# A change to a kernel

A Trainium2 kernel in raw Bass. Each change is traced through the code before it is run; then its result is given, and at the end why.

## The inputs

From the reference program:

~~~python
D_MODEL = 1024
BATCH = 1
SEQ = 512
DEPTH = 1
DEC_BATCH = 8
DEC_SEQ = 16
PAST_LEN = 128
CHUNK = 64
Q_BLOCK = 128
N_MIXERS = 2
SB_HEADS = 16
SB_HEAD_DIM = D_MODEL // SB_HEADS
RW_HEAD_DIM = 64
RW_HEADS = D_MODEL // RW_HEAD_DIM
DECAY_LORA = 64
AAA_LORA = 64
GATE_LORA = 160
N_EXPERTS = 16
N_GROUPS = 4
EXPERTS_PER_GROUP = N_EXPERTS // N_GROUPS
TOP_K = 2
D_EXPERT = 512
NORM_EPS = 1e-6
LNX_EPS = 64e-5
kernel_name = 'hybrid_stickbreak_rwkv7_grouped_moe_stream_step'
_drawn_inputs = setup_inputs
def setup_inputs(seed: int = 0) -> dict:
    key = jax.random.key(seed)
    ks = iter(jax.random.split(key, 48))
    f32 = jnp.float32
    nrm = lambda shape, scale: jax.random.normal(next(ks), shape, f32) * scale
    D = D_MODEL
    return {
        'x_prompt': nrm((BATCH, SEQ, D), 1.0),
        'x_sample': nrm((DEC_BATCH, DEC_SEQ, D), 1.0),
        'cache_sb_k': nrm((DEC_BATCH, PAST_LEN, SB_HEADS, SB_HEAD_DIM), 1.0),
        'cache_sb_v': nrm((DEC_BATCH, PAST_LEN, SB_HEADS, SB_HEAD_DIM), 1.0),
        'state_rw_wkv': nrm((DEC_BATCH, RW_HEADS, RW_HEAD_DIM, RW_HEAD_DIM), 0.5),
        'state_rw_shift': nrm((DEC_BATCH, 1, D), 1.0),
        'c_prompt': nrm((BATCH, D), 1.0),
        'c_sample': nrm((DEC_BATCH, D), 1.0),
        'ada_w': nrm((DEPTH, D, 6 * D), 0.5 * D ** -0.5),
        'ada_b': nrm((DEPTH, 6 * D), 0.02),
        'norm_mix_g': 1.0 + nrm((DEPTH, D), 0.02),
        'norm_ffn_g': 1.0 + nrm((DEPTH, D), 0.02),
        'final_norm_g': 1.0 + nrm((D,), 0.02),
        'sb_w_qkv': nrm((D, 3 * D), D ** -0.5),
        'sb_w_o': nrm((D, D), D ** -0.5),
        'rw_mu': jax.random.uniform(next(ks), (6, D), f32, 0.0, 1.0),
        'rw_w_r': nrm((D, D), D ** -0.5),
        'rw_w_k': nrm((D, D), D ** -0.5),
        'rw_w_v': nrm((D, D), D ** -0.5),
        'rw_w0': jax.random.uniform(next(ks), (D,), f32, -5.0, 0.0),
        'rw_w1': nrm((D, DECAY_LORA), D ** -0.5),
        'rw_w2': nrm((DECAY_LORA, D), 0.5 * DECAY_LORA ** -0.5),
        'rw_a0': nrm((D,), 0.3),
        'rw_a1': nrm((D, AAA_LORA), D ** -0.5),
        'rw_a2': nrm((AAA_LORA, D), 0.5 * AAA_LORA ** -0.5),
        'rw_g1': nrm((D, GATE_LORA), D ** -0.5),
        'rw_g2': nrm((GATE_LORA, D), GATE_LORA ** -0.5),
        'rw_k_k': 0.85 + nrm((D,), 0.02),
        'rw_k_a': 1.0 + nrm((D,), 0.02),
        'rw_r_k': nrm((RW_HEADS, RW_HEAD_DIM), 0.1),
        'rw_lnx_g': 1.0 + nrm((D,), 0.02),
        'rw_lnx_b': nrm((D,), 0.02),
        'rw_w_o': nrm((D, D), D ** -0.5),
        'router_w': nrm((D, N_EXPERTS), D ** -0.5),
        'router_bias': nrm((N_EXPERTS,), 0.01),
        'exp_w_gate': nrm((DEPTH, N_EXPERTS, D, D_EXPERT), D ** -0.5),
        'exp_w_up': nrm((DEPTH, N_EXPERTS, D, D_EXPERT), D ** -0.5),
        'exp_w_down': nrm((DEPTH, N_EXPERTS, D_EXPERT, D), D_EXPERT ** -0.5),
    }
def setup_inputs(seed=0):
    import zlib
    import numpy as np
    out = dict(_drawn_inputs(seed))
    spreads = {}
    factors = {'norm_mix_g': 3.01, 'final_norm_g': 2.883}
    for name, (base, spread) in spreads.items():
        noise = np.random.default_rng([zlib.crc32(name.encode()), seed]).standard_normal(out[name].shape)
        drawn = base * np.exp(spread * noise) if base else spread * noise
        out[name] = __import__('jax').numpy.asarray(drawn.astype(out[name].dtype))
    for name, factor in factors.items():
        out[name] = (out[name] * factor).astype(out[name].dtype)
    return out
~~~

## The kernel

This version passes the check below. Parts that the changes do not touch are left out, as marked.

~~~python
from contextlib import ExitStack
import concourse.bass as bass
from concourse import mybir
F32 = mybir.dt.float32
I32 = mybir.dt.int32
BF16 = mybir.dt.bfloat16
F32R = mybir.dt.float32r
ALU = mybir.AluOpType
ACT = mybir.ActivationFunctionType
AX_X = mybir.AxisListType.X
P = 128
D = 1024
KD = D // P
SEQ = 512
NS = 8
SS = 16
NSAM = NS * SS
PAST = 128
TOK = SEQ + NSAM
NT = TOK // P
NTP = SEQ // P
NC = 1 + NS
H = 16
HD = 64
NPAIR = H // 2
CW = 32
NG4 = P // CW
ADW = 512
BIAS_ROW = CW - 1
NE = 16
NGRP = 4
EPG = NE // NGRP
FE = 512
# ... lines 34 to 39 left out
def build(nc, io, ctx):
    def sb(name, shape, dt=F32, c=ctx):
        return c.enter_context(nc.sbuf_tensor(name, shape, dt))
    def next_place():
        return -(-nc.sbuf_base // 32) * 32
    def sem(name):
        return ctx.enter_context(nc.semaphore(name))
    x_tok = sb("x_tok", [P, NT, D])
    h_T_at = next_place()
    h_T = sb("h_T", [P, KD, TOK])
    ident = sb("ident", [P, P])
# ... lines 51 to 58 left out
    rstd = sb("rstd", [P, NT])
# ... lines 60 to 122 left out
    MAX_SLOTS = NE + 2 * TOK // P - 1
    exp_w = sb("exp_w", [P, 2, 3 * 4096])
    gate2 = sb("gate2", [P, 2, D])
    std2 = sb("std2", [P, NT])
# ... lines 127 to 138 left out
    cmp4 = sb("cmp4", [P, NT * NGRP, EPG, EPG])
    g_score = sb("g_score", [P, NT, NGRP])
    g_rank = sb("g_rank", [P, NT, NGRP])
    tok1 = sb("tok1", [P, NT])
    row_f = sb("row_f", [P, NT, 2])
    row_i = sb("row_i", [P, NT, 2], I32)
    gates12 = sb("gates12", [P, NT, 2])
    slot_iota = sb("slot_iota", [P, MAX_SLOTS + 1], I32)
# ... lines 147 to 152 stand in the diff
    slot_end = sb("slot_end", [P, NE])
    base = sb("base", [P, NE])
    ended = sb("ended", [P, MAX_SLOTS + 1, NE])
    TAB_E, TAB_N = 0, MAX_SLOTS + 1
    TAB_F = TAB_N + 1
    TAB_G = TAB_F + MAX_SLOTS + 1
    TAB_W = TAB_G + MAX_SLOTS + 1
    TAB_L = TAB_W + MAX_SLOTS + 1
    TAB = TAB_L + 1
    slot_f = sb("slot_f", [P, TAB])
    slot_tab = sb("slot_tab", [P, TAB], I32)
    fetch_w = sb("fetch_w", [P, NE - 1])
    sq_tmp = sb("sq_tmp", [P, D])
    tmp = sb("tmp", [P, D])
    phase_r = ExitStack()
    h2_tok = sb("h2_tok", [P, NT, D], c=phase_r)
    gate1 = sb("gate1", [P, 2, D], c=phase_r)
    shift2 = sb("shift2", [P, 2, D], c=phase_r)
    scale2 = sb("scale2", [P, 2, D], c=phase_r)
    phase_r.close()
    x_slot = sb("x_slot", [P, D])
    x_slotT_hi = sb("x_slotT_hi", [P, KD, P], F32R)
    x_slotT_lo = sb("x_slotT_lo", [P, KD, P], F32R)
    sig = sb("sig", [P, FE])
    hid = sb("hid", [P, FE])
    hidT = sb("hidT", [P, KF, P])
    y_slot = sb("y_slot", [P, D])
# ... lines 180 to 189 stand in the diff
    slots_in = nc.dram_tensor("slots_in", [ZIN * (NPAIR - 1) * P, D], F32, kind="Internal").ap()
    slots_out = nc.dram_tensor("slots_out", [(NE + 1 + ZOUT * (NPAIR - 1)) * P, D], F32, kind="Internal").ap()
    slots_in_z = slots_in.rearrange("(p n) (a c) -> p (n a) c", p=P, a=2)
    slots_out_z = slots_out[NE * P:, :].rearrange("(p n) (a c) -> p (n a) c", p=P, a=2)
    def zero_rows(n):
        return zeros[:, :].unsqueeze(1).to_broadcast([P, 2 * n, D // 2])
    z = ctx.enter_context(nc.psum_tensor("z", [P, ZC], F32))
    fill_ps = ctx.enter_context(nc.psum_tensor("fill_ps", [P, 2, 512], F32))
    def zb(b, a=0, e=512):
        return z[:, 512 * b + a:512 * b + e]
    def blocks_of(buf, first, step, n):
        lo = first - first % step
        return buf[:, lo:lo + step * n].rearrange("p (n c) -> p n c", c=step)[:, :, first % step:first % step + P]
    def two_of(buf, first, step):
        return bass.AP(tensor=buf, offset=first, ap=[[ZC, P], [step, 2], [1, P]])
# ... lines 205 to 225 left out
    y_stored = sem("y_stored")
# ... lines 227 to 268 left out
    rows_loaded = sem("rows_loaded")
    exp_loaded = [sem(f"{c}_loaded") for c in ("gate", "up", "down")]
    x_slot_loaded = sem("x_slot_loaded")
    second_loaded = sem("second_loaded")
    y_slot_stored = sem("y_slot_stored")
# ... lines 274 to 276 left out
    gathered = [sem(f"gathered{t}") for t in range(NT)]
# ... lines 278 to 292 left out
    std3_ready = sem("std3_ready")
    h2_ready = sem("h2_ready")
# ... lines 295 to 307 left out
    lo_ready = sem("lo_ready")
    unit_used = sem("unit_used")
    x_hi_ready = sem("x_hi_ready")
    x_slotT_mm = sem("x_slotT_mm")
    x_slotT_kept = sem("x_slotT_kept")
    gate_sig = sem("gate_sig")
    sig_step = sem("sig_step")
    hid_ready = sem("hid_ready")
    hidT_mm = sem("hidT_mm")
# ... lines 317 to 327 stand in the diff
        sp.dma_start(mod_rows[BIAS_ROW:BIAS_ROW + 1, :, :].rearrange("p a n -> p (a n)"),
                     io["ada_b"][0:1, 2 * D:6 * D]).then_inc(bias_loaded, 16)
        sp.wait_ge(o_ready, NPAIR)
        sp.wait_ge(kv_stored, 64 * NPAIR)
        sp.dma_start(g_ffn[:, :], io["norm_ffn_g"].to_broadcast([P, D])).then_inc(rows_loaded, 16)
        sp.wait_ge(consts_b, 12)
        sp.dma_start(router_w[:, :, 0:NE], io["router_w"].rearrange("(k p) e -> p k e", p=P)).then_inc(rows_loaded, 16)
        sp.dma_start(router_b[:, :], io["router_bias"].unsqueeze(0).to_broadcast([P, NE])).then_inc(rows_loaded, 16)
# ... lines 336 to 340 left out
        sp.dma_start(x_slot[:, :], slots_in[0:P, :]).then_inc(x_slot_loaded, 16)
        sp.dma_start(y_slot[:, :], slots_in[P:2 * P, :]).then_inc(second_loaded, 16)
        load_expert(sp, 2, 0, 0, None)
        for i in range(2):
            sp.wait_ge(exp_loaded[i], 16)
            load_expert(sp, i, 1, 1, None)
        sp.wait_ge(x_slotT_mm, 1)
        sp.dma_start(x_slot[:, :], slots_in[2 * P:3 * P, :]).then_inc(x_slot_loaded, 16)
        sp.wait_ge(exp_loaded[2], 16)
# ... lines 350 to 357 left out
        def fetch_over(i, j, fetch, cond):
            sp.wait_ge(exp_loaded[i], 16 * (j + 2))
            sp.nop(nofuse=True)
            load_expert(sp, i, fetch, fetch % 2, cond)
        def load_slot(j):
            sp.wait_ge(x_slotT_mm, j)
            sp.nop(nofuse=True)
            sp.dma_start(x_slot[:, :], slots_in[bass.ds(j * P, P), :]).then_inc(x_slot_loaded, 16)
        def store_slot(j):
            sp.wait_ge(y_slot_kept, j + 2)
            sp.nop(nofuse=True)
            sp.dma_start(slots_out[bass.ds(j * P, P), :], y_slot[:, :]).then_inc(y_slot_stored, 16)
        first = next_of(0)
        sp.wait_ge(lo_ready, RING)
        fetch_over(0, 0, *first)
        sp.wait_ge(lo_ready, 2 * RING)
        fetch_over(1, 0, *first)
        with sp.Fori(1, m + 1) as j:
            before, now = next_of(j - 1), next_of(j)
            sp.wait_ge(lo_ready, (2 * RING) * j + RING)
            fetch_over(0, j, *now)
            load_slot(j + 2)
            sp.wait_ge(lo_ready, (2 * RING) * (j + 1))
            fetch_over(1, j, *now)
            sp.wait_ge(down_ready, j)
            sp.nop(nofuse=True)
# ... lines 384 to 400 stand in the diff
        dst = exp_w[:, bass.ds(b, 1), i * 4096:(i + 1) * 4096].rearrange("p b (k f) -> p b k f", f=(FE, FE, D)[i])
        src = io[("exp_w_gate", "exp_w_up", "exp_w_down")[i]][0].rearrange("e (k p) f -> p e k f", p=P)
        sp.dma_start(dst, src[:, bass.ds(e, 1)], **more).then_inc(exp_loaded[i], 16)
    def raw_unit(b, u):
        return exp_w[:, bass.ds(b, 1), u * UK * FE:(u + 1) * UK * FE]
    def hi_unit(act, b, u):
        act.activation(w_hi[:, u % RING, :].unsqueeze(1), raw_unit(b, u), ACT.Copy).then_inc(hi_ready, 1)
    def lo_unit(dve, b, u):
        dve.tensor_tensor(w_lo[:, u % RING, :].unsqueeze(1), raw_unit(b, u), w_hi[:, u % RING, :].bitcast(F32).unsqueeze(1),
                          ALU.subtract).then_inc(lo_ready, 1)
    def slot_expert(eng, j):
        return eng.value_load(slot_tab[0:1, bass.ds(j, 1)], min_val=0, max_val=NE - 1)
    def slot_fetched(eng, j):
        return eng.value_load(slot_tab[0:1, bass.ds(j + TAB_W, 1)], min_val=16, max_val=16 * (MAX_SLOTS + 2))
    def phase_b_pool(pool):
# ... lines 416 to 421 left out
        pool.memset(cmp4[:, :, :, :], 0.0).then_inc(consts_b, 1)
        pool.iota(slot_iota[:, :], pattern=[[1, MAX_SLOTS + 1]], base=0, channel_multiplier=0).then_inc(consts_b, 1)
        pool.wait_ge(consts_b, 7)
        pool.affine_select(out=before_b[:, :], in_=before_b[:, :], compare_op=ALU.is_gt, fill=0.0, base=0,
                           pattern=[[1, P]], channel_multiplier=-1).then_inc(consts_b, 1)
        for g in range(NG4):
# ... lines 428 to 433 stand in the diff
            for r in range(2):
                pool.indirect_dma_start(out=slots_in[:, :], out_offset=bass.IndirectOffsetOnAxis(ap=row_i[:, t, r:r + 1], axis=0),
# ... lines 436 to 452 stand in the diff
        act.activation(dst, dst, ACT.Sqrt, scale=1.0 / D, bias=eps1[:, 0:1]).then_inc(done, 1)
    def phase_b_act(act):
        for r, dst in ((1, gate1), (3, shift2)):
            act.wait_ge(rows_mm, r + 1)
            act.activation(dst[:, 1, :], pair_ps(r), ACT.Copy).then_inc(rows_kept_act, 1)
        for k in range(NPAIR):
# ... lines 459 to 462 left out
            act.activation(wo_hi[:, k, :], w_o[:, k, D // 2:D], ACT.Copy).then_inc(wo_hi_ready, 1)
        for t in range(NT + 3):
# ... lines 465 to 467 left out
            if t >= 3:
# ... lines 469 to 472 left out
                act.activation(logits_T[:, :], fill_ps[:, 1, 0:P], ACT.Copy).then_inc(route_kept, 1)
# ... lines 474 to 477 left out
        act.wait_ge(exp_loaded[0], 16)
# ... lines 479 to 483 left out
        act.activation(zero_a[:, :], eps1[:, :], ACT.Sigmoid).then_inc(table_set, 1)
        act.wait_ge(table_set, 2)
        act.activation(zero_a[:, :], eps1[:, :], ACT.Copy).then_inc(y_slot_kept, 1)
        act.wait_ge(y_slot_kept, 1)
        def this_up(j):
            b = slot_expert(act, j) % 2
            act.wait_ge(exp_loaded[1], slot_fetched(act, j))
            for u in range(RING):
                act.wait_ge(unit_used, (2 * RING) * j + u + 1)
                hi_unit(act, b, RING + u)
            act.wait_ge(unit_used, (2 * RING) * j + RING)
            act.activation(sig[:, :], zb(0), ACT.Sigmoid).then_inc(gate_sig, 1)
        def next_gate(j):
            b = slot_expert(act, j + 1) % 2
            act.wait_ge(exp_loaded[0], slot_fetched(act, j + 1))
            for u in range(RING):
                act.wait_ge(unit_used, (2 * RING) * j + RING + u + 1)
                hi_unit(act, b, u)
        def keep_y(j):
# ... lines 503 to 508 stand in the diff
            act.wait_ge(table_set, j + 1)
            act.activation(zero_a[:, :], eps1[:, :], ACT.Sigmoid).then_inc(table_set, 1)
            this_up(j)
            next_gate(j)
# ... lines 513 to 528 stand in the diff
        dve.tensor_tensor(wo_lo[:, k, cols], w_o[:, k, cols], wo_hi[:, k, :].bitcast(F32),
                          ALU.subtract).then_inc(wo_lo_ready, 1)
    def keep_rows(dve, rs):
        for r in rs:
            kind, part = r // 2, r % 2
            dve.wait_ge(rows_mm, r + 1)
            if kind == 2:
                dve.wait_ge(rows_loaded, 48)
                dve.scalar_tensor_tensor(out=scale2[:, part, :], in0=pair_ps(r), scalar=1.0, in1=g_ffn[:, :],
                                         op0=ALU.add, op1=ALU.mult).then_inc(rows_kept, 1)
            else:
                dst = {0: gate1, 1: shift2, 3: gate2}[kind]
                dve.tensor_copy(dst[:, part, :], pair_ps(r)).then_inc(rows_kept, 1)
    def add_projected(dve, q):
        c, t = divmod(q, NT)
        cols = slice(c * D // 2, (c + 1) * D // 2)
# ... lines 545 to 550 left out
        dve.tensor_tensor(tmp[:, cols], zb(q % 4), gate1[:, t // NTP, cols], ALU.mult).then_inc(proj_kept, 1)
        dve.wait_ge(proj_kept, q + 1)
        dve.tensor_tensor(x_tok[:, t, cols], x_tok[:, t, cols], tmp[:, cols], ALU.add).then_inc(proj_added, 1)
    def phase_b_dve(dve):
        n_step = [0]
        def step(ins):
            n_step[0] += 1
            ins.then_inc(route_step, 1)
            dve.wait_ge(route_step, n_step[0])
# ... lines 560 to 566 left out
        for t in range(NT + 2):
            if t < NT:
                add_projected(dve, NT + t)
            if 1 <= t <= NT:
# ... lines 571 to 576 left out
                dve.tensor_tensor(h2_tok[:, u, :], h2_tok[:, u, :], shift2[:, part, :], ALU.add).then_inc(h2_ready, 1)
# ... lines 578 to 582 left out
        dve.wait_ge(rows_loaded, 48)
# ... lines 584 to 630 left out
        dve.tensor_copy(row_i[:, :, :], row_f[:, :, :]).then_inc(rows_known, 1)
# ... lines 632 to 644 left out
        step(dve.tensor_copy(slot_f[:, TAB_L:TAB], slot_end[:, NE - 2:NE - 1]))
        step(dve.tensor_reduce(slot_f[:, TAB_W:TAB_L], ended[:, :, 0:NE - 1], AX_X, ALU.add))
        step(dve.tensor_scalar(slot_f[:, TAB_W:TAB_L], slot_f[:, TAB_W:TAB_L], 16.0, None, ALU.add))
        dve.tensor_copy(slot_tab[:, :], slot_f[:, :]).then_inc(slots_known, 1)
        for r, src in ((0, sel), (1, rows)):
            step(dve.tensor_tensor(r_tmp[:, :, :], src[:, :, :], row_f[:, :, r:r + 1].to_broadcast([P, NT, NE]), ALU.is_equal))
            step(dve.tensor_tensor(r_tmp[:, :, :], r_tmp[:, :, :], s_e[:, :, :], ALU.mult))
            step(dve.tensor_reduce(gates12[:, :, r], r_tmp[:, :, :], AX_X, ALU.add))
        dve.wait_ge(slots_known, 1)
        m = dve.value_load(slot_tab[0:1, TAB_N:TAB_N + 1], min_val=NE - 2, max_val=MAX_SLOTS - 2)
        def keep_slotT(j):
            dve.wait_ge(x_slotT_mm, j + 1)
            rows_T = z[:, 2048:3072].rearrange("p (k c) -> p k c", c=P)
            dve.tensor_copy(x_slotT_hi[:, :, :], rows_T).then_inc(x_hi_ready, 1)
# ... lines 659 to 667 stand in the diff
            lo_unit(dve, 0, u)
        dve.wait_ge(scattered, 16 * 2 * NT)
        dve.tensor_copy(zero_f[:, :], eps1[:, :]).then_inc(hid_ready, 1)
        keep_slotT(0)
        def rest_of_up(j, us=range(RING)):
            b = slot_expert(dve, j) % 2
            for u in us:
                dve.wait_ge(hi_ready, (2 * RING) * j + RING + u + 1)
                lo_unit(dve, b, RING + u)
        def keep_hidT(j):
            dve.wait_ge(hidT_mm, j + 1)
            dve.tensor_copy(hidT[:, :, :], fill_ps[:, 0, :].rearrange("p (k c) -> p k c", c=P)).then_inc(hidT_kept, 1)
        def gate_by_sig(j):
            dve.wait_ge(gate_sig, j + 1)
            dve.tensor_tensor(sig[:, :], sig[:, :], zb(0), ALU.mult).then_inc(sig_step, 1)
        def keep_hid(j):
            dve.wait_ge(sig_step, j + 1)
            dve.wait_ge(unit_used, (2 * RING) * (j + 1))
            dve.tensor_tensor(hid[:, :], sig[:, :], zb(1), ALU.mult).then_inc(hid_ready, 1)
        def gated(j):
            gate_by_sig(j)
            b = slot_expert(dve, j + 1) % 2
            for u in range(RING):
                if u == RING // 2:
                    keep_hid(j)
                    keep_slotT(j + 1)
                dve.wait_ge(hi_ready, (2 * RING) * (j + 1) + u + 1)
                lo_unit(dve, b, u)
        rest_of_up(0)
        gated(0)
        with dve.Fori(1, m + 1) as j:
# ... lines 699 to 731 stand in the diff
        def spread(r):
            kind, part = r // 2, r % 2
            for c in range(2):
                j, out = 2 * kind + c, pair_ps(r)[:, 512 * c:512 * c + 512]
                if kind < 3:
                    pe.wait_ge(rows_lo_ready, j + 1)
                    acc(out, sel_tok_r[:, part, :], rows_hi[:, j, :], start=True)
                    mm = acc(out, sel_tok_r[:, part, :], rows_lo[:, j, :], stop=True)
                else:
                    mm = acc(out, sel_tok_r[:, part, :].bitcast(F32), mod_rows[:, j, :], start=True, stop=True)
# ... lines 742 to 770 left out
        def turn_h2(u):
            pe.wait_ge(h2_ready, u + 1)
# ... lines 773 to 809 left out
        for t in range(NT + 1):
            for u in range(min(t, NT - 1) + 1):
                mm = acc(fill_ps[:, 1, NE * t:NE * (t + 1)], before_b[:, :] if u == t else ones_b[:, :],
                         chosen_b[:, u, :], start=(t == 0), stop=(u == min(t, NT - 1)))
        mm.then_inc(places_mm, 1)
        def turn_slot(src):
# ... lines 816 to 822 stand in the diff
        def half_in(j, i, us=range(RING)):
            for u in us:
                pe.wait_ge(lo_ready, (2 * RING) * j + i * RING + u + 1)
                for k in range(UK * u, UK * (u + 1)):
                    cols = slice((k - UK * u) * FE, (k - UK * u + 1) * FE)
                    acc(zb(i), x_slotT_hi[:, k, :], w_hi[:, u, cols], start=(k == 0))
                    acc(zb(i), x_slotT_hi[:, k, :], w_lo[:, u, cols])
                    mm = acc(zb(i), x_slotT_lo[:, k, :], w_hi[:, u, cols], stop=(k == KD - 1))
                mm.then_inc(unit_used, 1)
        def turn_hid(j):
            pe.wait_ge(hid_ready, j + 2)
            for k in range(KF):
                mm = pe.transpose(fill_ps[:, 0, k * P:(k + 1) * P], hid[:, k * P:(k + 1) * P], ident[:, :])
# ... lines 836 to 839 left out
        def out(j):
            b = slot_expert(pe, j) % 2
            pe.wait_ge(exp_loaded[2], slot_fetched(pe, j))
            pe.wait_ge(y_slot_kept, j + 1)
            pe.wait_ge(hidT_kept, j + 1)
# ... lines 845 to 849 left out
            mm.then_inc(down_ready, 1)
        pe.wait_ge(x_slotT_kept, 1)
        pe.wait_ge(hid_ready, 1)
        half_in(0, 0)
        pe.wait_ge(second_loaded, 16)
        turn_slot(y_slot)
        half_in(0, 1)
        with pe.Fori(1, m + 1) as j:
            pe.wait_ge(x_slotT_kept, j + 1)
            pe.wait_ge(hid_ready, j + 1)
            half_in(j, 0)
            turn_hid(j - 1)
            next_slot(j)
            half_in(j, 1)
# ... lines 864 to 891 stand in the diff
    def _(sp):
        sp.dma_start(c_rows[0:1, :], io["c_prompt"]).then_inc(c_loaded, 16)
        sp.dma_start(c_rows[1:NC, :], io["c_sample"]).then_inc(c_loaded, 16)
        sp.dma_start(in_rows[0:6 * KD, :], io["ada_b"].rearrange("o (k p) -> (o k) p", p=P)).then_inc(c_loaded, 16)
        sp.dma_start(in_rows[6 * KD:7 * KD, :], io["norm_mix_g"].rearrange("o (k p) -> (o k) p", p=P)).then_inc(c_loaded, 16)
        sp.dma_start(in_rows[7 * KD:8 * KD, :], io["norm_ffn_g"].rearrange("o (k p) -> (o k) p", p=P)).then_inc(c_loaded, 16)
        sp.dma_start(x_tok[:, 0:NTP, :], xp_v).then_inc(x_loaded, 16)
        sp.dma_start(x_tok[:, NTP, :], xs_v).then_inc(x_loaded, 16)
        for j in range(4):
            sp.dma_start(ada_w[:, j] if j < 3 else ada_w3[:, :, :], ada_v[:, :, j * ADW:(j + 1) * ADW]).then_inc(ada_loaded[j], 16)
        def load_pair(p, first):
            if not first:
                sp.wait_ge(fill_ready, (p - 1) * FILLS + 4)
            for c in range(3):
                sp.dma_start(w_pair[:, c], qkv_v[:, :, bass.ds(p * P + c * D, P)]).then_inc(wqkv_loaded[c], 16)
            if not first:
                sp.wait_ge(fill_ready, (p - 1) * FILLS + 6)
            sp.dma_start(past_k[:, :, :], ck_v[:, :, bass.ds(p * P, P)]).then_inc(past_k_loaded, 16)
        def store_pair(p):
            sp.wait_ge(fill_kept, (p + 1) * FILLS)
            c = bass.ds(p * P, P)
            sp.dma_start(kp_v[:, :, c], k_tok[:, 0:NTP, :]).then_inc(kv_stored, 16)
            sp.dma_start(vp_v[:, :, c], v_tok[:, 0:NTP, :]).then_inc(kv_stored, 16)
            sp.dma_start(ks_v[:, c], k_tok[:, NTP, :]).then_inc(kv_stored, 16)
            sp.dma_start(vs_v[:, c], v_tok[:, NTP, :]).then_inc(kv_stored, 16)
# ... lines 917 to 920 left out
        sp.dma_start(slots_out_z[:, 0:2, :], zero_rows(1)).then_inc(y_slot_stored, 16)
        load_pair(1, False)
        def serve_pair(p, more):
            sp.dma_start(slots_in_z[:, bass.ds(p * 2 * ZIN, 2 * ZIN), :], zero_rows(ZIN)).then_inc(zeros_stored, 16)
            sp.dma_start(slots_out_z[:, bass.ds(p * 2 * ZOUT + 2, 2 * ZOUT), :], zero_rows(ZOUT)).then_inc(zeros_stored, 16)
# ... lines 926 to 929 left out
            sp.dma_start(past_v[:, :, :], cv_v[:, :, bass.ds((p + 1) * P, P)]).then_inc(past_v_loaded, 16)
            sp.wait_ge(ada_mm, p + 5)
            sp.dma_start(ada_w[:, 0], ada_v[:, :, bass.ds((p + 5) * ADW, ADW)]).then_inc(ada_loaded[0], 16)
# ... lines 933 to 940 left out
    def _(pool):
        pool.memset(ident[:, :], 0.0).then_inc(consts_set, 1)
# ... lines 943 to 950 left out
        pool.affine_select(out=ident[:, :], in_=ident[:, :], compare_op=ALU.not_equal, fill=1.0, base=0,
                           pattern=[[-1, P]], channel_multiplier=1).then_inc(consts_set, 1)
        pool.affine_select(out=ntri[:, :], in_=ntri[:, :], compare_op=ALU.is_ge, fill=0.0, base=0,
                           pattern=[[-1, P]], channel_multiplier=1).then_inc(consts_set, 1)
        for g in range(NG4):
            pool.wait_ge(consts_set, 10 + 3 * g)
            pool.affine_select(out=sum_sel[:, :], in_=sum_sel[:, :], compare_op=ALU.not_equal, fill=1.0,
                               base=-CW * g, pattern=[[-1, NC]], channel_multiplier=1).then_inc(consts_set, 1)
            pool.affine_select(out=sel_tok[:, 0, :], in_=sel_tok[:, 0, :], compare_op=ALU.not_equal, fill=1.0,
                               base=-CW * g, pattern=[[0, P]], channel_multiplier=1).then_inc(consts_set, 1)
            pool.affine_select(out=sel_tok[:, 1, :], in_=sel_tok[:, 1, :], compare_op=ALU.not_equal, fill=1.0,
                               base=-CW * g - 1, pattern=[[-1, NS], [0, SS]],
                               channel_multiplier=1).then_inc(consts_set, 1)
        pool.wait_ge(consts_set, 10 + 3 * NG4)
        pool.affine_select(out=sel_tok[:, :, :], in_=sel_tok[:, :, :], compare_op=ALU.not_equal, fill=1.0,
                           base=-BIAS_ROW, pattern=[[0, 2], [0, P]], channel_multiplier=1).then_inc(consts_set, 1)
        def causal(buf, half):
            for first, step, n in (((0, 512, 3), (1408, 512, 1)), ((1536, 384, 2), (2048, 256, 4)))[half]:
                v = buf[:, first:first + P] if n == 1 else blocks_of(buf, first, step, n)
                last = pool.affine_select(out=v, in_=v, compare_op=ALU.is_gt, fill=0.0, base=0,
                                          pattern=[[0, n], [1, P]] if n > 1 else [[1, P]], channel_multiplier=-1)
            return last
        def mask(buf, ready, done, p):
            pool.wait_ge(ready, 2 * p + 1)
            pool.nop(nofuse=True)
            causal(buf, 0).then_inc(done, 1)
            pool.wait_ge(ready, 2 * p + 2)
            pool.nop(nofuse=True)
            causal(buf, 1).then_inc(done, 1)
            pool.wait_ge(done, 3 * p + 2)
            pool.nop(nofuse=True)
            v = blocks_of(buf, SELF, 512, 2).rearrange("p a (s q) -> p a s q", s=NS)
            pool.affine_select(out=v, in_=v, compare_op=ALU.is_ge, fill=0.0, base=0,
                               pattern=[[0, 2], [-SS, NS], [0, SS]], channel_multiplier=1).then_inc(done, 1)
# ... lines 985 to 989 left out
    def _(act):
        act.wait_ge(c_loaded, 80)
        act.activation(c_tmp[0:NC, :], c_rows[0:NC, :], ACT.Sigmoid).then_inc(silu_sig, 1)
        act.wait_ge(x_loaded, 32)
        for t in range(NT):
            act.activation(x_sq, x_tok[:, t, :], ACT.Square, accum_out=rstd[:, t:t + 1]).then_inc(sq_ready, 1)
            act.wait_ge(sq_ready, t + 1)
        act.wait_ge(consts_set, 8)
        act.activation(rstd[:, :], rstd[:, :], ACT.Sqrt, scale=1.0 / D, bias=eps1[:, 0:1]).then_inc(std_ready, 1)
        for t in range(NT):
            act.wait_ge(rstd_ready, 1)
            act.activation(xs[t], x_tok[:, t, :], ACT.Copy, scale=rstd[:, t:t + 1]).then_inc(xs_ready, 1)
        def split_w(p, cs=range(3)):
            for c in cs:
                act.wait_ge(wqkv_loaded[c], 16 * (p + 1))
                act.activation(wp_hi[:, c], w_pair[:, c], ACT.Copy).then_inc(wp_hi_ready, 1)
        act.wait_ge(ada_mm, 3)
        split_w(0, [0])
        for k in range(KD):
            act.wait_ge(hT_ready, k + 1)
            act.activation(h_hi[:, k, 0:SEQ], h_T[:, k, 0:SEQ], ACT.Copy).then_inc(h_hi_ready, 1)
        split_w(0, [1, 2])
        act.wait_ge(hT_ready, KD + 2 * KD)
        act.activation(h_hi[:, :, SEQ:TOK], h_T[:, :, SEQ:TOK], ACT.Copy).then_inc(h_hi_ready, 1)
        split_w(1)
        def attend(p, split, last=False):
# ... lines 1016 to 1022 left out
            for i, a in enumerate(halves):
                act.wait_ge(sp_masked, 3 * p + (1, 3)[i])
                act.activation(sp_hi[:, a], ew_sp[:, a], ACT.Copy).then_inc(sp_hi_ready, 1)
            act.activation(sums_hi[:, :, 0:P], blocks_of(ew_sp, 2048, 512, 2), ACT.Copy).then_inc(sums_hi_ready, 1)
            act.wait_ge(sums_ready, 3 * p + 3)
            act.activation(sums_hi[:, :, P:4 * P], sp_sums[:, :, P:4 * P], ACT.Copy).then_inc(sums_hi_ready, 1)
            if last:
                act.wait_ge(fill_ready, NPAIR * FILLS)
                act.wait_ge(o_kept, NPAIR - 1)
                for k in range(NPAIR - 2):
                    act.activation(o_hi[:, k, :], o_T[:, k, :], ACT.Copy).then_inc(o_hi_ready, 1)
# ... lines 1034 to 1036 left out
            if last:
                act.wait_ge(wo_loaded, 16)
                act.wait_ge(ada_mm, 4 + NPAIR)
                for k in range(NPAIR):
                    act.activation(wo_hi[:, k, :], w_o[:, k, 0:D // 2], ACT.Copy).then_inc(wo_hi_ready, 1)
                act.wait_ge(bias_loaded, 16)
                for j in range(6):
                    act.activation(rows_hi[:, j, :], mod_rows[:, j, :], ACT.Copy).then_inc(rows_hi_ready, 1)
            act.wait_ge(o_ready, p + 1)
            act.activation(o_T[:, bass.ds(p, 1), 0:SEQ], zb(0).unsqueeze(1), ACT.Copy)
            act.activation(o_T[:, bass.ds(p, 1), SEQ:TOK], zb(1, 0, P).unsqueeze(1), ACT.Copy).then_inc(o_kept, 1)
            if split:
                split_w(p + 2)
            if last:
                for k in (NPAIR - 2, NPAIR - 1):
                    act.wait_ge(o_kept, k + 2)
                    act.activation(o_hi[:, k, :], o_T[:, k, :], ACT.Copy).then_inc(o_hi_ready, 1)
# ... lines 1054 to 1059 left out
    def _(dve):
        dve.wait_ge(silu_sig, 1)
        dve.tensor_tensor(c_rows[0:NC, :], c_rows[0:NC, :], c_tmp[0:NC, :], ALU.mult).then_inc(silu_ready, 1)
# ... lines 1063 to 1071 left out
        dve.reciprocal(rstd[:, :], rstd[:, :]).then_inc(rstd_ready, 1)
# ... lines 1073 to 1076 left out
        dve.tensor_tensor(mod_T[:, :, :], fill_ps[:, 0, 0:2 * KD * NC].rearrange("p (k c) -> p k c", c=NC),
                          ada_bT[:, 0:2 * KD].unsqueeze(2).to_broadcast([P, 2 * KD, NC]), ALU.add).then_inc(small_dve, 1)
# ... lines 1079 to 1221 left out
    def _(pe):
# ... lines 1223 to 1260 left out
        def project(p, f, first=False):
# ... lines 1262 to 1294 left out
        def acc(out, lhsT, rhs, start=False, stop=False):
            return pe.matmul(out, lhsT, rhs, start=start, stop=stop, skip_group_check=True)
        def acc(out, lhsT, rhs, start=False, stop=False):
            return pe.matmul(out, lhsT, rhs, start=start, stop=stop, skip_group_check=True)
# ... lines 1299 to 1379 left out
        project(0, 0, first=True)
# ... lines 1381 to 1411 left out
~~~

## The check

Each version is built for the chip and then run in the instruction-level simulator with its race detector on. The run must end, and the outputs must be finite and agree with the reference within bounds. A version can fail by a data race, a semaphore race, a deadlock, NaN or inf, wrong values, a read of memory that it has not written, or a refusal by the build. The simulator fills memory that was never written with NaN and refuses most reads of bytes that still belong to an earlier tile.

## Change 1, to the kernel above

~~~diff
--- before.py
+++ after.py
@@ -147,6 +147,7 @@
     iota_f = sb("iota_f", [P, MAX_SLOTS + 1])
     limits = sb("limits", [P, NT])
     count = sb("count", [P, NE])
+    over_at = next_place()
     over = sb("over", [P, NE, NT])
     n_slots = sb("n_slots", [P, NE])
     ones_e = sb("ones_e", [P, NE])
@@ -180,10 +181,24 @@
     RING = 4
     UK = KD // RING
     w_lo = sb("w_lo", [P, RING, UK * FE], F32R)
-    gate_diag = sb("gate_diag", [P, NT, 2, P])
+    last_pick = sb("last_pick", [P, NT, P])
+    last_pick_T = sb("last_pick_T", [P, NT * P])
+    lane = sb("lane", [P, P], I32)
+    lane_f = sb("lane_f", [P, P])
+    y_last = x_slot
+    fetch_i = nc.alloc_sbuf_tensor_at("fetch_i", [P, NT, 2], I32, offset=over_at, align_bytes=32)
+    small = cmp4[:, :, :, :].rearrange("p a b c -> p (a b c)")
+    limit = small[:, 0:3]
+    within = small[:, 8:8 + 2 * NT].rearrange("p (t r) -> p t r", r=2)
+    fetch_f = small[:, 24:24 + 2 * NT].rearrange("p (t r) -> p t r", r=2)
+    last_gate = small[:, 40:40 + NT]
+    last_at = small[:, 48:48 + NT]
+    moved = small[:, 56:56 + NT]
     w_hi = nc.alloc_sbuf_tensor_at("w_hi", [P, RING, UK * FE], F32R, offset=h_T_at, align_bytes=32)
-    y_rows = exp_w[:, 0, 0:NT * 2 * D].rearrange("p (t r n) -> p t r n", r=2, n=D)
-    g_fin = exp_w[:, 1, 4096:4096 + D]
+    early_y = exp_w[:, 0, 0:NT * D].rearrange("p (t n) -> p t n", n=D)
+    late_y = exp_w[:, 0, NT * D:2 * NT * D].rearrange("p (t n) -> p t n", n=D)
+    g_fin = exp_w[:, 0, 2 * NT * D:2 * NT * D + D]
+    TILES = (NT - 1,) + tuple(range(NT - 1))
     g_ffn = tmp
     ZIN = -(-(MAX_SLOTS + 1) // (NPAIR - 1))
     ZOUT = -(-(MAX_SLOTS - NE - 1) // (NPAIR - 1))
@@ -317,11 +332,20 @@
     hidT_kept = sem("hidT_kept")
     down_ready = sem("down_ready")
     y_slot_kept = sem("y_slot_kept")
-    first_gathered = sem("first_gathered")
-    mixed = sem("mixed")
-    mix_kept = sem("mix_kept")
-    x2_ready = sem("x2_ready")
-    x2_last_ready = sem("x2_last_ready")
+    early_gathered = [sem(f"early_gathered{t}") for t in range(NT)]
+    lane_set = sem("lane_set")
+    fetch_known = sem("fetch_known")
+    pick_ready = sem("pick_ready")
+    pick_turned = sem("pick_turned")
+    pick_kept = sem("pick_kept")
+    early_step = sem("early_step")
+    x_added = sem("x_added")
+    late_step = sem("late_step")
+    all_but_last = sem("all_but_last")
+    last_y_kept = sem("last_y_kept")
+    last_mm = sem("last_mm")
+    sample_step = sem("sample_step")
+    final_step = sem("final_step")
     y_ready = sem("y_ready")
     def phase_b_sync(sp):
         sp.wait_ge(ada_kept, 4 + NPAIR)
@@ -384,17 +408,17 @@
             fetch_over(2, j - 1, *before)
             store_slot(j - 1)
         store_slot(m)
-        store_slot(m + 1)
         sp.wait_ge(x_slot_loaded, 16 * (m + 2))
         sp.nop(nofuse=True)
         for i, count in enumerate((m + 3, m + 3, m + 2)):
             sp.wait_ge(exp_loaded[i], 16 * count)
             sp.nop(nofuse=True)
+        sp.wait_ge(down_ready, m + 1)
         sp.dma_start(g_fin, io["final_norm_g"].unsqueeze(0).to_broadcast([P, D])).then_inc(rows_loaded, 16)
-        for t in range(NT):
-            sp.wait_ge(y_ready, t + 1)
+        for i, t in enumerate(TILES):
+            sp.wait_ge(y_ready, i + 1)
             dst = yp_v[:, t, :] if t < NTP else ys_v
-            sp.dma_start(dst, y_rows[:, t, 0, :]).then_inc(y_stored, 16)
+            sp.dma_start(dst, early_y[:, t, :]).then_inc(y_stored, 16)
         sp.wait_ge(y_stored, 16 * NT)
     def load_expert(sp, i, e, b, cond):
         more = {} if cond is None else {"cond": cond}
@@ -428,6 +452,8 @@
             pool.wait_ge(consts_b, 8 + g)
             pool.affine_select(out=expert_sel[:, :], in_=expert_sel[:, :], compare_op=ALU.not_equal, fill=1.0,
                                base=-CW * g, pattern=[[-1, NE]], channel_multiplier=1).then_inc(consts_b, 1)
+        pool.wait_ge(h2_ready, NT)
+        pool.iota(lane[:, :], pattern=[[1, P]], base=0, channel_multiplier=0).then_inc(lane_set, 1)
         pool.wait_ge(zeros_stored, 32 * (NPAIR - 1))
         pool.wait_ge(rows_known, 1)
         for t in range(NT):
@@ -436,17 +462,26 @@
                                         in_=h2_tok[:, t, :], in_offset=None).then_inc(scattered, 16)
         pool.wait_ge(slots_known, 1)
         m = pool.value_load(slot_tab[0:1, TAB_N:TAB_N + 1], min_val=NE - 2, max_val=MAX_SLOTS - 2)
-        before_last = pool.value_load(slot_tab[0:1, TAB_L:TAB], min_val=NE - 1, max_val=MAX_SLOTS - 1)
-        for r, slots in ((0, before_last), (1, m + 2)):
-            pool.wait_ge(y_slot_stored, slots * 16 + 16)
+        pool.wait_ge(fetch_known, 1)
+        for i in range(2):
+            pool.wait_ge(exp_loaded[i], 16 * (m + 3))
             pool.nop(nofuse=True)
-            for t in range(NT):
-                pool.indirect_dma_start(out=y_rows[:, t, r, :], out_offset=None, in_=slots_out[:, :],
-                                        in_offset=bass.IndirectOffsetOnAxis(ap=row_i[:, t, r:r + 1], axis=0)
-                                        ).then_inc(gathered[t] if r else first_gathered, 16)
-        for t in range(NT - 1):
-            pool.wait_ge(mix_kept, t + 1)
-            pool.tensor_tensor(x_tok[:, t, :], x_tok[:, t, :], y_rows[:, t, 0, :], ALU.add).then_inc(x2_ready, 1)
+        pool.wait_ge(lo_ready, (2 * RING) * (m + 1))
+        pool.nop(nofuse=True)
+        pool.wait_ge(y_slot_stored, 16 * (m + 1))
+        pool.nop(nofuse=True)
+        for t in TILES:
+            pool.indirect_dma_start(out=early_y[:, t, :], out_offset=None, in_=slots_out[:, :],
+                                    in_offset=bass.IndirectOffsetOnAxis(ap=fetch_i[:, t, 0:1], axis=0)
+                                    ).then_inc(early_gathered[t], 16)
+        pool.wait_ge(exp_loaded[2], 16 * (m + 2))
+        pool.nop(nofuse=True)
+        pool.wait_ge(y_slot_stored, 16 * (m + 2))
+        pool.nop(nofuse=True)
+        for t in TILES:
+            pool.indirect_dma_start(out=late_y[:, t, :], out_offset=None, in_=slots_out[:, :],
+                                    in_offset=bass.IndirectOffsetOnAxis(ap=fetch_i[:, t, 1:2], axis=0)
+                                    ).then_inc(gathered[t], 16)
     def rms(act, src, dst, done, count):
         act.activation(sq_tmp[:, :], src, ACT.Square, accum_out=dst).then_inc(sq_ready, 1)
         act.wait_ge(sq_ready, count)
@@ -503,6 +538,8 @@
             act.wait_ge(down_ready, j + 1)
             act.wait_ge(y_slot_stored, 16 * (j + 1))
             act.activation(y_slot[:, :], z[:, 1024:2048], ACT.Copy).then_inc(y_slot_kept, 1)
+        act.wait_ge(pick_turned, 1)
+        act.activation(last_pick_T[:, :], z[:, 2048:2048 + NT * P], ACT.Copy).then_inc(pick_kept, 1)
         this_up(0)
         next_gate(0)
         with act.Fori(1, m + 1) as j:
@@ -513,16 +550,21 @@
             keep_y(j - 1)
         act.wait_ge(table_set, m + 2)
         act.activation(zero_a[:, :], eps1[:, :], ACT.Sigmoid).then_inc(table_set, 1)
-        this_up(m + 1)
-        keep_y(m)
-        keep_y(m + 1)
+        b = slot_expert(act, m + 1) % 2
+        act.wait_ge(exp_loaded[1], slot_fetched(act, m + 1))
+        for u in range(RING):
+            act.wait_ge(unit_used, (2 * RING) * (m + 1) + u + 1)
+            hi_unit(act, b, RING + u)
+            if u == 0:
+                keep_y(m)
+        act.wait_ge(unit_used, (2 * RING) * (m + 1) + RING)
+        act.activation(sig[:, :], zb(0), ACT.Sigmoid).then_inc(gate_sig, 1)
         act.wait_ge(table_set, m + 3)
         act.activation(zero_a[:, :], eps1[:, :], ACT.Sqrt).then_inc(table_set, 1)
-        for t in range(NT - 1):
-            act.wait_ge(x2_ready, t + 1)
-            rms(act, x_tok[:, t, :], std2[:, t:t + 1], std3_ready, 2 * NT + t + 1)
-        act.wait_ge(x2_last_ready, 1)
-        rms(act, x_tok[:, NT - 1, :], std2[:, NT - 1:NT], std3_ready, 3 * NT)
+        keep_y(m + 1)
+        for i, t in enumerate(TILES):
+            act.wait_ge(final_step if t == NT - 1 else last_mm, 1 if t == NT - 1 else i + 1)
+            rms(act, x_tok[:, t, :] if t == NT - 1 else last_ps(i), std2[:, t:t + 1], std3_ready, 2 * NT + i + 1)
     def rest_of_wo(dve, c, k):
         cols = slice(c * D // 2, (c + 1) * D // 2)
         dve.wait_ge(wo_hi_ready, c * NPAIR + k + 1)
@@ -659,9 +701,31 @@
             dve.wait_ge(x_hi_ready, j + 1)
             dve.tensor_tensor(x_slotT_lo[:, :, :], rows_T, x_slotT_hi[:, :, :].bitcast(F32),
                               ALU.subtract).then_inc(x_slotT_kept, 1)
+        for i, first in enumerate((-2.0 * P, -1.0 * P, -2.0 * P - 1.0)):
+            step(dve.tensor_scalar(limit[:, i:i + 1], slot_end[:, NE - 1:NE], float(P), first, ALU.mult, ALU.add))
+        row0, row1, gate_0, gate_1 = row_f[:, :, 0], row_f[:, :, 1], gates12[:, :, 0], gates12[:, :, 1]
+        step(dve.tensor_scalar(within[:, :, 0], row0, limit[:, 0:1], None, ALU.is_lt))
+        step(dve.tensor_scalar(within[:, :, 1], row1, limit[:, 1:2], None, ALU.is_lt))
+        step(dve.tensor_scalar(fetch_f[:, :, 0], row0, limit[:, 2:3], None, ALU.min))
+        step(dve.tensor_tensor(moved, row1, row0, ALU.subtract))
+        step(dve.tensor_tensor(moved, moved, within[:, :, 1], ALU.mult))
+        step(dve.tensor_tensor(fetch_f[:, :, 1], moved, row0, ALU.add))
+        dve.tensor_copy(fetch_i[:, :, :], fetch_f).then_inc(fetch_known, 1)
+        step(dve.tensor_scalar(last_at, row1, limit[:, 1:2], None, ALU.subtract))
+        step(dve.tensor_tensor(moved, gate_1, within[:, :, 1], ALU.mult))
+        step(dve.tensor_tensor(last_gate, gate_1, moved, ALU.subtract))
+        step(dve.tensor_copy(gate_1, moved))
+        step(dve.tensor_tensor(moved, gate_0, within[:, :, 0], ALU.mult))
+        step(dve.tensor_tensor(within[:, :, 0], gate_0, moved, ALU.subtract))
+        step(dve.tensor_copy(gate_0, moved))
+        step(dve.tensor_tensor(moved, within[:, :, 0], within[:, :, 1], ALU.mult))
+        step(dve.tensor_tensor(moved, within[:, :, 0], moved, ALU.subtract))
+        step(dve.tensor_tensor(gate_1, gate_1, moved, ALU.add))
+        dve.wait_ge(lane_set, 1)
+        step(dve.tensor_copy(lane_f[:, :], lane[:, :]))
         for t in range(NT):
-            for r in range(2):
-                step(dve.tensor_scalar(gate_diag[:, t, r, :], ident[:, :], gates12[:, t, r:r + 1], None, ALU.mult))
+            dve.tensor_scalar(last_pick[:, t, :], lane_f[:, :], last_at[:, t:t + 1], last_gate[:, t:t + 1],
+                              ALU.is_equal, ALU.mult).then_inc(pick_ready, 1)
         keep_rows(dve, (6, 7))
         for u in range(RING):
             dve.wait_ge(hi_ready, u + 1)
@@ -699,33 +763,68 @@
             rest_of_up(j)
             keep_hidT(j - 1)
             gated(j)
-        rest_of_up(m + 1, range(RING - 1))
+        def gated_y(buf, t, r, done):
+            dve.wait_ge((early_gathered, gathered)[r][t], 16)
+            dve.scalar_tensor_tensor(out=buf[:, t, :], in0=buf[:, t, :], scalar=gates12[:, t, r:r + 1],
+                                     in1=gate2[:, t // NTP, :], op0=ALU.mult, op1=ALU.mult).then_inc(done, 1)
+        def add_early(i):
+            t = TILES[i]
+            dve.wait_ge(early_step, i + 1)
+            dve.tensor_tensor(x_tok[:, t, :], x_tok[:, t, :], early_y[:, t, :], ALU.add).then_inc(x_added, 1)
+        def add_late(i):
+            t = TILES[i]
+            dve.wait_ge(late_step, i + 1)
+            dve.wait_ge(x_added, i + 1)
+            dve.tensor_tensor(x_tok[:, t, :], x_tok[:, t, :], late_y[:, t, :], ALU.add).then_inc(all_but_last, 1)
+        def finish(i):
+            t = TILES[i]
+            dve.wait_ge(std3_ready, i + 1)
+            step(dve.reciprocal(rstd[:, t:t + 1], std2[:, t:t + 1]))
+            dve.scalar_tensor_tensor(out=early_y[:, t, :], in0=last_ps(i) if i else x_tok[:, t, :], scalar=rstd[:, t:t + 1],
+                                     in1=g_fin, op0=ALU.mult, op1=ALU.mult).then_inc(y_ready, 1)
         keep_hidT(m)
-        rest_of_up(m + 1, range(RING - 1, RING))
+        rest_of_up(m + 1, range(1))
+        for i in range(3):
+            gated_y(early_y, TILES[i], 0, early_step)
+        rest_of_up(m + 1, range(1, RING))
         gate_by_sig(m + 1)
+        for i in range(3, NT):
+            gated_y(early_y, TILES[i], 0, early_step)
         keep_hid(m + 1)
         keep_hidT(m + 1)
-        dve.wait_ge(rows_loaded, 64)
-        for t in range(NT + 2):
-            if t < NT:
-                dve.wait_ge(mixed, t + 1)
-                dve.tensor_tensor(y_rows[:, t, 0, :], mix_ps(t), gate2[:, t // NTP, :], ALU.mult).then_inc(mix_kept, 1)
-            if t == NT - 1:
-                dve.wait_ge(mix_kept, NT)
-                dve.tensor_tensor(x_tok[:, t, :], x_tok[:, t, :], y_rows[:, t, 0, :], ALU.add).then_inc(x2_last_ready, 1)
-            if t >= 2:
-                u = t - 2
-                dve.wait_ge(std3_ready, u + 1)
-                step(dve.reciprocal(rstd[:, u:u + 1], std2[:, u:u + 1]))
-                dve.scalar_tensor_tensor(out=y_rows[:, u, 0, :], in0=x_tok[:, u, :], scalar=rstd[:, u:u + 1],
-                                         in1=g_fin, op0=ALU.mult, op1=ALU.mult).then_inc(y_ready, 1)
+        for i in range(NT - 1):
+            add_early(i)
+        gated_y(late_y, TILES[0], 1, late_step)
+        add_late(0)
+        dve.wait_ge(down_ready, m + 2)
+        for c in range(2):
+            dve.tensor_tensor(y_last[:, 512 * c:512 * c + 512], zb(2 + c), gate2[:, 0, 512 * c:512 * c + 512],
+                              ALU.mult).then_inc(last_y_kept, 1)
+        add_early(NT - 1)
+        gated_y(late_y, TILES[1], 1, late_step)
+        add_late(1)
+        gated_y(late_y, TILES[2], 1, late_step)
+        add_late(2)
+        dve.wait_ge(last_mm, 1)
+        dve.tensor_tensor(late_y[:, NT - 1, :], last_ps(0), gate2[:, 1, :], ALU.mult).then_inc(sample_step, 1)
+        dve.wait_ge(sample_step, 1)
+        dve.tensor_tensor(x_tok[:, NT - 1, :], x_tok[:, NT - 1, :], late_y[:, NT - 1, :], ALU.add).then_inc(final_step, 1)
+        for i in range(3, NT):
+            gated_y(late_y, TILES[i], 1, late_step)
+            add_late(i)
+            if i == 3:
+                dve.wait_ge(rows_loaded, 64)
+                finish(0)
+        for i in range(1, NT):
+            finish(i)
     def pair_ps(r):
         b = 2 * (r % 3) if r < 6 else 2 * (7 - r)
         return z[:, 512 * b:512 * b + 1024]
-    def mix_ps(t):
-        if t == 3:
+    def last_ps(i):
+        if i == 2:
             return fill_ps[:, :, :].rearrange("p a n -> p (a n)")
-        return z[:, 1024 * (t % 4):1024 * (t % 4) + 1024]
+        b = (0, 4, None, 2, 0)[i]
+        return z[:, 512 * b:512 * b + 1024]
     def phase_b_pe(pe):
         def acc(out, lhsT, rhs, start=False, stop=False):
             return pe.matmul(out, lhsT, rhs, start=start, stop=stop, skip_group_check=True)
@@ -816,7 +915,12 @@
             for k in range(KD):
                 mm = pe.transpose(z[:, 2048 + k * P:2048 + (k + 1) * P], src[:, k * P:(k + 1) * P], ident[:, :])
             mm.then_inc(x_slotT_mm, 1)
+        for t in range(NT):
+            pe.wait_ge(pick_ready, t + 1)
+            mm = pe.transpose(z[:, 2048 + t * P:2048 + (t + 1) * P], last_pick[:, t, :], ident[:, :])
+        mm.then_inc(pick_turned, 1)
         pe.wait_ge(x_slot_loaded, 16)
+        pe.wait_ge(pick_kept, 1)
         turn_slot(x_slot)
         pe.wait_ge(slots_known, 1)
         m = pe.value_load(slot_tab[0:1, TAB_N:TAB_N + 1], min_val=NE - 2, max_val=MAX_SLOTS - 2)
@@ -864,28 +968,41 @@
             out(j - 1)
         pe.wait_ge(x_slotT_kept, m + 2)
         pe.wait_ge(hid_ready, m + 2)
-        half_in(m + 1, 0)
         turn_hid(m)
-        half_in(m + 1, 1, range(1))
+        half_in(m + 1, 0, range(1))
         out(m)
-        half_in(m + 1, 1, range(1, RING))
+        half_in(m + 1, 0, range(1, RING))
+        half_in(m + 1, 1)
         turn_hid(m + 1)
         out(m + 1)
         pe.wait_ge(y_slot_kept, m + 3)
-        pe.wait_ge(first_gathered, 16 * NT)
-        def mix(t, r):
+        pe.wait_ge(hidT_kept, m + 2)
+        def last_rows(i):
+            t = TILES[i]
+            if i == 4:
+                pe.wait_ge(sample_step, 1)
             for c in range(2):
                 cols = slice(512 * c, 512 * c + 512)
-                mm = acc(mix_ps(t)[:, cols], gate_diag[:, t, r, :], y_rows[:, t, r, cols], start=(r == 0), stop=(r == 1))
+                if i == 1:
+                    pe.wait_ge(last_y_kept, c + 1)
+                mm = acc(last_ps(i)[:, cols], last_pick_T[:, t * P:(t + 1) * P], (y_last if i else y_slot)[:, cols],
+                         start=True, stop=(i == 0))
             return mm
-        for t in range(4):
-            mix(t, 0)
-        for t in range(NT):
-            if t == 2:
-                pe.wait_ge(mix_kept, 1)
-                mix(4, 0)
-            pe.wait_ge(gathered[t], 16)
-            mix(t, 1).then_inc(mixed, 1)
+        def other_rows(i):
+            pe.wait_ge(all_but_last, i + 1)
+            for c in range(2):
+                cols = slice(512 * c, 512 * c + 512)
+                mm = acc(last_ps(i)[:, cols], ident[:, :], x_tok[:, TILES[i], cols], stop=True)
+            mm.then_inc(last_mm, 1)
+        last_rows(0).then_inc(last_mm, 1)
+        last_rows(1)
+        last_rows(2)
+        other_rows(1)
+        last_rows(3)
+        other_rows(2)
+        last_rows(4)
+        other_rows(3)
+        other_rows(4)
     FILLS = 9
     block = ctx.enter_context(nc.Block())
     @block.sync
~~~

### Trace

1. Diff in order:
 - Allocation: `over_at`; `fetch_i` over `over`; `last_pick`, `last_pick_T`, `lane`, `lane_f` replace `gate_diag`; `y_last = x_slot`; `small` views of `cmp4`; `early_y`, `late_y`, `g_fin` in `exp_w` buffer 0.
 - Semaphores: 18 new, 5 gone.
 - SP: `store_slot(m + 1)` dropped, wait on `down_ready` added, output order `TILES`.
 - Pool: `lane` iota; gathers through `fetch_i`.
 - Act: `last_pick_T` copy; new tail order; `rms` from PSUM.
 - DVE: index and gate arithmetic, `last_pick`, new tail.
 - PE: pick transposes in banks 4 and 5; new tail; `last_rows`, `other_rows`.

2. Space. After `phase_r.close()` the old phase held 20480 + 3 × 8192 = 45056 bytes. New residents: x_slot 4096, two x_slotT 8192, sig, hid, hidT 6144, y_slot 4096, w_lo 16384, sum 38912; last_pick 2560, last_pick_T 2560, lane 512, lane_f 512 end at 45056. The phase peak is not exceeded.

3. Does `lane` overwrite live data? It lies at 44032, in `scale2` (36864 to 45056). Pool waits `h2_ready` NT, incremented by the shift2 add that follows the scale multiply. `last_pick` is written later by DVE, and `last_pick_T` only after `pick_turned`. Closed. `small` ends at 61 of 320 elements, and `fetch_i` takes 40 of 320 bytes; the routing lines that read cmp4 and over are left out.

4. Index arithmetic. NT = 5. With total slots m+2, limits are mP, (m+1)P and mP−1. Early fetch is min(row0, mP−1), so slots 0..m−1. Late fetch is row1, or row0 when row1 is in slot m+1. The old `before_last` says row0 lies below slot_end[NE−2], so row0 < (m+1)P. A row0 in slot m forces row1 into m+1, and its gate moves to `gate_1`. All rows get their gate once; `last_gate` with `last_at` covers slot m+1. Values close.

5. Pick transposes: z[2048:2688], banks 4 and 5. `keep_rows(dve, (6, 7))` reads banks 2,3 and 0,1. Act copies, increments `pick_kept`, and PE waits for it before `turn_slot(x_slot)`. DVE fills all picks before blocking on PE. No cycle.

6. Gathers into exp_w buffer 0. Slot m+1 is expert 15, buffer 1. `lo_ready` 8(m+1) covers gate and up of slots 0..m; `exp_loaded` m+3 covers all fetches. Late data reach column 10240, in the down area: Pool waits `exp_loaded[2]` m+2 and `y_slot_stored` 16(m+2), which follows `down_ready` m+1. `g_fin` waits `down_ready` m+1. Closed.

7. Stores. Store m is issued only after `keep_y(m)`, which waits 16(m+1), so Pool's early wait cannot be met by store m's partial counts. Slot m+1 is never gathered. Closed.

8. Tail progress. Act's `keep_y(m)` after unit 0 waits `down_ready` m+1; PE reaches `out(m)` after one gate unit, needing `hidT_kept` m+1, which DVE gives first. Then hi units 1..3 proceed. `last_mm` goes 1 to 5, and `all_but_last` matches. No deadlock.

9. PSUM of the tail. `last_ps(0)` banks 0,1; (1) 4,5; (2) fill_ps; (3) 2,3; (4) 0,1 after `sample_step`. `last_rows(3)` follows `y_slot_kept` m+3 and `last_y_kept` 2. PE writes are ordered. The two readers of banks 2,3 remain: Act's `keep_y(m + 1)` reads `z[:, 1024:2048]` after `down_ready` m+2; DVE reads `zb(2 + c)` after `dve.wait_ge(down_ready, m + 2)`. Does anything order them? DVE earlier waited for `gathered[4]`, which comes from `y_slot_stored` 16(m+2), the same event that releases `keep_y(m+1)`. No DVE wait names `y_slot_kept`. Unordered reads of one bank by ScalarE and VectorE: the Trainium skill (PSUM) says read against read also raises the collision when they overlap. The gather's latency probably keeps them apart, so this is possible rather than certain.

10. `y_last` is x_slot, so who else writes it? Loads of x_slot: slot 0, slot 2, then `load_slot(j + 2)` for j = 1..m, unconditional. For m = 14 the last is slot 16, beyond the real slots 0..15. It is the (m+2)th x_slot load, a useless prefetch. It waits `x_slotT_mm` m+2, which `next_slot(m)` supplies; hence `next_slot(m)` cannot wait for that load.

11. Who waits for its end? The printed wait is SP's `sp.wait_ge(x_slot_loaded, 16 * (m + 2))`, after `store_slot(m)`. Only the `g_fin` load and output stores follow it. DVE meets that through `rows_loaded` 64, just before `finish(0)`, long after `y_last` is written. Before the write, DVE's waits are `early_gathered`, `gathered[4]`, `down_ready`, `gate_sig`, `hidT_mm`, `unit_used` and its own steps. Pool's gathers wait `exp_loaded`, `lo_ready`, `y_slot_stored`. PE's tail waits `x_slotT_kept`, `hid_ready`, `y_slot_kept`, `hidT_kept`. None carries x_slot_loaded 16(m+2).

12. Does queue order close it? Store m is issued by SP after that load, and its completion reaches DVE through Pool. But the Trainium skill (DMA) states that completion is not FIFO per issuing engine and that a later DMA's full count says nothing of an earlier one. So the DMA write of x_slot and DVE's write of `y_last`, and PE's reads of it, stay unordered. This holds for any m, since the load always runs.

13. DVE remainder: `add_late(i)` waits `late_step` and `x_added`; the sample add follows `late_step` waits of later DVE instructions. `finish` overwrites `early_y` after its use. Nothing further.

14. Weighing: indices, space and progress hold. The unordered prefetch into x_slot against `y_last` is met on every schedule by an ordering-based detector; the shared read of banks 2,3 is a second hazard of the same kind. The forecast is a data race, with doubt left over whether the detector takes one queue's DMAs as ordered.

Verdict before the run: it fails with a data race (chance of passing: 24 in 100).

### Result

The version failed with a data race.

~~~text
PsumBankConflict: PSUM bank conflict (core 0): Activation READ(z) and the earlier DVE READ(z) both use PSUM bank 2, partitions 0-31, and nothing orders them: the earlier instruction is DVE instruction #675 and engine Activation is only synchronized with DVE instructions through #668.
Prior Instruction I-2413 : DVE TensorTensor wait:S[down_ready]>=R[DVE_tmp_2384] out=[dt.float32@x_slot_set:[[1024, 128], [1, 512]]] in=[dt.float32@z_set+1024:[[3072, 128], [1, 512]], dt.float32@gate2_set:[[2048, 128], [1, 512]]] op=AluOpType.mult  update:S[last_y_kept]++1
Current Instruction I-1386 : ACT Activation wait:S[y_slot_stored]>=R[Activation_tmp_1383] out=[dt.float32@y_slot_set:[[1024, 128], [1, 1024]]] in=[dt.float32@z_set+1024:[[3072, 128], [1, 1024]], 0, 1, 0] func=ActivationFunctionType.Copy  update:S[y_slot_kept]++1
~~~

## Trying a fix

Step 9 found this fault: DVE #675 is the `y_last` multiply on bank 2, and the Activation read is `keep_y(m + 1)`, synchronized with DVE only through #668. The repair makes DVE wait for `y_slot_kept` m+3, and for `x_slot_loaded` 16(m+2) against steps 10 to 12.

~~~diff
--- before.py
+++ after.py
@@ -797,5 +797,6 @@
         gated_y(late_y, TILES[0], 1, late_step)
         add_late(0)
-        dve.wait_ge(down_ready, m + 2)
+        dve.wait_ge(y_slot_kept, m + 3)
+        dve.wait_ge(x_slot_loaded, 16 * (m + 2))
         for c in range(2):
             dve.tensor_tensor(y_last[:, 512 * c:512 * c + 512], zb(2 + c), gate2[:, 0, 512 * c:512 * c + 512],
~~~

`y_slot_kept` counts one for the set-up copy and one per `keep_y`, so m+3 marks the last Activation read and carries `down_ready` m+2. `x_slot_loaded` ends at 16(m+2). Neither event needs a later DVE instruction, since SP issues that load before store m, so no cycle is seen. What remains is that the first message may have hidden a later tail fault or wrong values, a moderate risk. Chance of passing: 80 in 100.

The patched version passed the check.

The run confirms that the `y_slot_kept` wait cures the fault; the patched version was not run on a chip. It gives up any overlap of the two readers, even on different banks. "marks the last Activation read" is false: `rms` later reads banks 2 and 3 through `last_ps(3)`; m+3 marks the last `keep_y`. The `x_slot_loaded` wait was not tested alone and is likely redundant, since `keep_y(m + 1)` already waits for `y_slot_stored` 16(m+2).

## Why change 1 failed

The deciding rule is on the Trainium skill's PSUM page: ScalarE and VectorE reads of one bank and quadrant raise `PSUM_COLLISION` and mostly return wrong data when they overlap. By that page, a chip can raise the error when these reads overlap; this was not run on a chip. Before the change no DVE read touched these banks beside `keep_y(m + 1)`, and PE waited for that copy before mixing into them.

The trace in hindsight. Step 9 found the reported pair, but step 14 put a wrong cause first.

Step 9's "The gather's latency probably keeps them apart" is a guess, and the message faults the missing order itself ("nothing orders them"). If `out(m + 1)` ends last, `down_ready` m+2 releases both readers together.

Step 12, "stay unordered", is likely false. The load of x_slot and the later store m both move 128 rows, so likely k = 16. The DMA page that step 12 cites also says that each engine's increment lands after every earlier write of that engine. With k = 16 for both, `y_slot_stored` 16(m+2) covers the load. The non-FIFO warning concerns a later DMA on fewer engines.

Step 14's "met on every schedule by an ordering-based detector" is not borne out: the prior instruction in the message writes x_slot, yet the message names a bank conflict and no race on x_slot. The patched version adds a wait there, so its pass does not test the point.

Steps 3, 4 and 6 lean partly on left-out lines. Step 11's lists of waits are incomplete: DVE also waits for `hi_ready` in `rest_of_up`, and PE for `lo_ready` in `half_in`.

To carry over. When a change lets a second engine use a PSUM bank and quadrant that another engine still uses, reads against reads included, look for an order between the two uses, by a direct wait or through a chain of waits: a shared producer semaphore releases both and orders neither. Before saying that a later DMA's full count leaves an earlier DMA's writes open, count the engines each uses; without a wait, a later DMA's reads and data writes are still not ordered after an earlier DMA's writes.
